# A change to a kernel

A Trainium2 kernel in raw Bass. Each change is traced through the code before it is run; then its result is given, and at the end why.

## The inputs

From the reference program:

~~~python
D_MODEL = 1024
BATCH = 1
SEQ = 512
DEPTH = 1
DEC_BATCH = 8
DEC_SEQ = 1
PAST_LEN = 4096
PAGE_SIZE = 128
MIX_WIDTH = D_MODEL
LRU_WIDTH = MIX_WIDTH // 2
LRU_HEADS = 8
LRU_HEAD_DIM = LRU_WIDTH // LRU_HEADS
CONV_WIDTH = 4
LRU_C = 8.0
MLA_WIDTH = MIX_WIDTH - LRU_WIDTH
MLA_HEADS = 8
QK_NOPE_DIM = 64
QK_ROPE_DIM = 32
QK_HEAD_DIM = QK_NOPE_DIM + QK_ROPE_DIM
V_HEAD_DIM = MLA_WIDTH // MLA_HEADS
Q_LORA_RANK = 256
KV_LORA_RANK = 128
ROPE_THETA = 10000.0
ATTN_SCALE = QK_HEAD_DIM ** -0.5
D_FF = 2816
FFN_CONV_WIDTH = 3
Q_BLOCK = 128
EPS = 1e-6
IN_COLS = 2 * LRU_WIDTH + Q_LORA_RANK + KV_LORA_RANK + QK_ROPE_DIM
IN_SPLITS = (LRU_WIDTH, 2 * LRU_WIDTH, 2 * LRU_WIDTH + Q_LORA_RANK,
             2 * LRU_WIDTH + Q_LORA_RANK + KV_LORA_RANK)
kernel_name = 'hymba_rglru_mla_convffn_adaln_step'
~~~

The reference program's inputs, by name, type and shape:

~~~text
x_prompt: float32 [1, 512, 1024]
x_sample: float32 [8, 1, 1024]
cache_kv_latent: float32 [1, 320, 128, 128]
cache_k_rope: float32 [1, 320, 128, 32]
state_lru_h: float32 [1, 8, 512]
state_lru_conv: float32 [1, 8, 3, 512]
state_ffn_conv: float32 [1, 8, 2, 5632]
page_table: int32 [8, 32]
c_prompt: float32 [1, 1024]
c_sample: float32 [8, 1024]
w_ada: float32 [1, 1024, 6144]
b_ada: float32 [1, 6144]
norm1_g: float32 [1, 1024]
w_in: float32 [1, 1024, 1440]
lru_conv_w: float32 [1, 4, 512]
lru_conv_b: float32 [1, 512]
lru_w_a: float32 [1, 8, 64, 64]
lru_b_a: float32 [1, 512]
lru_w_x: float32 [1, 8, 64, 64]
lru_b_x: float32 [1, 512]
lru_lambda: float32 [1, 512]
q_lora_norm_g: float32 [1, 256]
w_uq: float32 [1, 256, 768]
q_nope_norm_g: float32 [1, 64]
q_rope_norm_g: float32 [1, 32]
kv_lora_norm_g: float32 [1, 128]
k_rope_norm_g: float32 [1, 32]
w_ukv: float32 [1, 128, 1024]
k_nope_norm_g: float32 [1, 64]
lru_out_norm_g: float32 [1, 512]
mla_out_norm_g: float32 [1, 512]
w_o: float32 [1, 1024, 1024]
norm2_g: float32 [1, 1024]
w_up: float32 [1, 1024, 5632]
ffn_conv_w: float32 [1, 3, 5632]
ffn_conv_b: float32 [1, 5632]
w_down: float32 [1, 2816, 1024]
~~~

## The kernel

This version passes the check below. Parts that the changes do not touch are left out, as marked.

~~~python
import math
from contextlib import ExitStack
import concourse.bass as bass
from concourse import mybir
F32 = mybir.dt.float32
FR = mybir.dt.float32r
I32 = mybir.dt.int32
ALU = mybir.AluOpType
ACT = mybir.ActivationFunctionType
AX = mybir.AxisListType
RMAX = bass.bass_isa.ReduceOp.max
P = 128
D = 1024
KT = D // P
NP, NS = 512, 8
T = NP + NS
# ... lines 17 to 25 left out
FF = 2816
FT = FF // P
# ... lines 28 to 33 left out
SCALE = float(QK) ** -0.5
# ... lines 35 to 98 left out
class Steps:
    def __init__(self, eng, sem):
        self.eng, self.sem, self.n, self.base = eng, sem, 0, 0
    def did(self, ins):
        ins.then_inc(self.sem, 1)
        self.n += 1
        return self.base + self.n
    def need(self, v):
        self.eng.wait_ge(self.sem, v)
    def seq(self, ins):
        self.need(self.did(ins))
    def enter(self, i, per):
        self.start, self.base, self.n, self.per = self.n, self.n + i * per, 0, per
    def leave(self, laps):
        assert self.n == self.per, (self.n, self.per)
        self.n, self.base = self.start + laps * self.per, 0
# ... lines 115 to 126 left out
def number_jobs():
    used, jobs, n = [J_COL[0] // 4 + 1, J_ROW[1] // 4 + 1, J_COL[1] // 4 + 1, J_N1 // 4 + 1], {}, 1
    for name in IN_ORDER:
        slot = 3 if name[0] == "r" else n % 3
# ... lines 131 to 133 left out
    for name, slot in PREP_ORDER:
# ... lines 135 to 137 left out
J_IN, USED = number_jobs()
def job(n):
    return n % 4 + 4 * (USED[n % 4] + n // 4)
# ... lines 141 to 149 left out
RB_SIZE = 13200
POFF = [0, P, 3 * P, 6 * P]
# ... lines 152 to 180 left out
        for u in range(NS + 1):
            for name in BANKS[b]:
                if name in OF_FORMER and u > 0 or name in OF_FIRST and u == 0 or name not in OF_FORMER + OF_FIRST and u < NS:
                    at[b][name, u] = len(at[b])
    return at
# ... lines 186 to 200 stand in the diff
            return ctx.enter_context(nc.sbuf_tensor(name, shape, dt))
        def parts_at(name, shape, at):
            size = 4 * math.prod(shape[1:])
            return [nc.alloc_sbuf_tensor_at(f"{name}_{part}", shape, FR, offset=at + n * size) for n, part in enumerate(("high", "low"))]
        def sem(name):
            return ctx.enter_context(nc.semaphore(name))
# ... lines 207 to 210 left out
        xT = sb("xT", [P, KT, T])
        h_at = -(-nc.sbuf_base // 32) * 32
        hT = sb("hT", [P, KT, T])
        sq_at = -(-nc.sbuf_base // 32) * 32
        sq = sb("sq", [P, KT, T])
        rs = sb("rs", [P, T])
        modT = sb("modT", [P, 48, 9])
        gmod = sb("gmod", [P, KT, 9])
        cT = sb("cT", [P, KT, 32])
        small = sb("small", [P, 64])
# ... lines 221 to 224 left out
        UT = sb("UT", [P, 10, 2 * FT])
        FS = sb("FS", [P, 2 * FT, 2 * NS])
        rw_at = -(-nc.sbuf_base // 32) * 32
        RW = sb("RW", [P, 12288])
        rb_at = -(-nc.sbuf_base // 32) * 32
        RB = sb("RB", [P, RB_SIZE])
# ... lines 231 to 234 left out
        ident, ones = C("ident"), C("ones")
        def pr(name, k=0, n=1, rows=(0, P)):
            return par[rows[0]:rows[1], ROWS[name] + k:ROWS[name] + k + n]
# ... lines 238 to 249 left out
        XC, TI, AA, TA, GG = [RB[:, n:n + LT * T].rearrange("p (t n) -> p t n", t=LT) for n in (2092, 4172, 6252, 9040, 11120)]
# ... lines 251 to 269 left out
        QBD = sb("QBD", [P, NS, 4, HEADS])
# ... lines 271 to 275 left out
        ut_free = UT[:, :, :].rearrange("p n m -> p (n m)")
# ... lines 277 to 285 left out
        snd_all = [RB[:, 8336 + 288 * e:8336 + 288 * e + 288] for e in range(2)]
        assert 288 == ALLT * HEADS + GROUP - HEADS and 6256 + 8 * KWW == 8336 and 8336 + 2 * 288 <= 9040
        snd = [x[:, 0:ALLT * HEADS] for x in snd_all]
        srd = [ut_free[:, 0:KTILES * HEADS], RB[:, 12656:12656 + KTILES * HEADS]]
# ... lines 290 to 294 left out
        ktok = RB[:, 4172:6220].rearrange("p (a n) -> p a n", a=4)
        vtok = XX[:, :, 0:HEADS * VD]
        sq_all = sq[:, :, :].rearrange("p k n -> p (k n)")
        qtok = sq_all[:, 0:4 * HEADS * QK].rearrange("p (a n) -> p a n", a=4)
        headq, headk = sq_all[:, 3072:3584], sq_all[:, 3584:4096]
        qs_sq = RW[:, 12096:12288]
# ... lines 301 to 310 stand in the diff
        nm, l_, rl = [prep[:, 720 + 4 * n:724 + 4 * n] for n in range(3)]
        keyT = BD[:, :, :, :].rearrange("p g t n -> p (g t n)")
        hpt = nc.alloc_sbuf_tensor_at("head_probs_turned", [P, 4, NP], F32, offset=bd_at)
        hp = RW[:, 10752:10752 + 10 * P]
        recH = nc.alloc_sbuf_tensor_at("recurrent_high", [P, LT, T], FR, offset=bd_at)
        recL = nc.alloc_sbuf_tensor_at("recurrent_low", [P, LT, T], FR, offset=behind_at)
        assert 2 * LT * P + 3 * T >= LT * T and 5 * 160 + 2 * LW + 720 >= LT * T
        mxH, mxL = parts_at("mixed", [P, LT, T], rb_at)
        mixed_high = [recH[:, k, :] for k in range(LT)] + [mxH[:, k, :] for k in range(LT)]
        mixed_low = [recL[:, k, :] for k in range(LT)] + [mxL[:, k, :] for k in range(LT)]
        hpt_last = sq[:, 0:4, 0:NP]
        woH, woL = parts_at("output_weights", [P, 2, KT, P], rw_at + 4 * 8192)
        first_at = [rw_at + 4 * n for n in (4224, 5248, 6272)]
        woH0, woH1, woL0 = [nc.alloc_sbuf_tensor_at(f"first_output_weights{n}", [P, KT, P], FR, offset=at) for n, at in enumerate(first_at)]
        woL1 = nc.alloc_sbuf_tensor_at("first_output_weights3", [P, KT, P], FR, offset=sq_at + 4 * 3120)
        wo_high = [woH0[:, :, :], woH1[:, :, :]] + [woH[:, m % 2, :, :] for m in range(2, KT)]
        wo_low = [woL0[:, :, :], woL1[:, :, :]] + [woL[:, m % 2, :, :] for m in range(2, KT)]
        woR = [RB[:, n:n + KT * P].rearrange("p (k n) -> p k n", k=KT) for n in (4176, 5200, 6256)]
        n_lat = ALLT * P
        n_kr = 36 * ROPE
        lat = [RW[:, e * n_lat:e * n_lat + KTILES * P].rearrange("p (c d) -> p c d", c=KTILES) for e in (1, 0)]
        kr_ = [RW[:, 2 * n_lat + e * n_kr:2 * n_lat + (e + 1) * n_kr].rearrange("p (c d) -> p c d", c=36) for e in range(2)]
# ... lines 333 to 339 stand in the diff
        assert nc.sbuf_base >= behind_at + 4 * 4 * KT * P
        wup = RW[:, 0:4096].rearrange("p (c k n) -> p c k n", c=2, k=2 * KT)
        wuH, wuL = parts_at("up_weights", [P, 2 * KT, P], rw_at + 4 * 4096)
        wdn = RW[:, 0:2 * FT * P].rearrange("p (c k n) -> p c k n", c=2, k=FT)
        wdH, wdL = zip(parts_at("down_weights0", [P, FT, P], h_at), parts_at("down_weights1", [P, FT, P], rw_at + 4 * 2 * FT * P))
        PIECES = ((0, 3), (3, FT // 2), (FT // 2, FT))
        UW = 2 + T
# ... lines 347 to 353 stand in the diff
        assert 2 * FT * P <= KT * T + 1536
        ps = [ctx.enter_context(nc.psum_tensor(f"ps{i}", [P, 2, 512], F32)) for i in range(4)]
        psum_full = [sem(f"psum_full{i}") for i in range(4)]
        psum_free = [sem(f"psum_free{i}") for i in range(4)]
        def halves(j, rows=(0, P)):
            return ps[j % 4][rows[0]:rows[1], :, 0:H]
        def flat(j):
            return ps[j % 4][:, :, :].rearrange("p a b -> p (a b)")
# ... lines 362 to 368 left out
        s_nsum = sem("squares_added")
        s_ada = [sem(f"w_ada_in{i}") for i in range(4)]
        s_ada2 = [sem(f"w_ada_second_in{i}") for i in range(4)]
        s_hp = sem("h_scaled")
        s_shift = sem("norm1_shift_known")
        s_gain = sem("norm1_gains_known")
# ... lines 375 to 382 left out
        s_sq = sem("squares_done")
        s_rs = sem("rstd_done")
        s_h = sem("normed_done")
# ... lines 386 to 435 left out
        s_sm = sem("decode_score_steps")
        s_d8 = sem("decode_residual_scaled")
        s_pads = sem("conv_pads_cleared")
        s_ut = sem("last_rows_kept")
# ... lines 440 to 445 stand in the diff
        s_mhi = sem("mixed_high")
        s_mlo = sem("mixed_low")
        s_wohi = sem("output_weights_high")
        s_wolo = sem("output_weights_low")
# ... lines 450 to 457 left out
        s_hlo = sem("normed_low")
        s_dec2 = sem("samples_second_normed")
# ... lines 460 to 462 left out
        s_fst = sem("ffn_state_in")
# ... lines 464 to 482 left out
        def full(eng, j, lap=0):
            eng.wait_ge(psum_full[j % 4], j // 4 + 1 + lap)
        def claim(eng, j, lap=0):
            if j // 4 >= 1 or not isinstance(lap, int):
                eng.wait_ge(psum_free[j % 4], j // 4 + lap)
        def free_value(j, lap=0):
            return j // 4 + 1 + lap
# ... lines 490 to 516 left out
        def _(sp):
# ... lines 518 to 523 left out
            def modulation(c, slot, done):
                n, q = c // 4, c % 4
                sp.dma_start(ring[:, slot, :, :], wa[:, 2 * q:2 * q + 2, D * MOD_BLOCK[n]:D * MOD_BLOCK[n] + D]).then_inc(done, 16)
# ... lines 527 to 575 left out
            for a in range(5):
                sp.wait_ge(psum_free[(J_LOUT[a]) % 4], free_value(J_LOUT[a]))
# ... lines 578 to 581 left out
            for a in range(5, 7):
                sp.wait_ge(psum_free[(J_LOUT[a]) % 4], free_value(J_LOUT[a]))
# ... lines 584 to 596 left out
                sp.dma_start(woR[m % 3], wo[:, :, P * m:P * m + P]).then_inc(s_wo[m % 3], 16)
            bfull(sp, "pv", NS)
            wu = t["w_up"].rearrange("l (k p) (g n) -> p (l k) g n", p=P, g=2)
            def up_weights(c, m):
                for g in range(2):
# ... lines 602 to 608 stand in the diff
                for e in range(2):
                    sp.wait_ge(s_wlo, 4 * i + 2 * e - 2)
                    up_weights(e, bass.ds(2 * P * i + P * e, P))
            def last_rows():
                sp.wait_ge(psum_free[J_FT % 4], free_value(J_FT))
# ... lines 614 to 617 left out
            for m in range(KT):
                if m == 1:
                    full(sp, up_job(2 * FT - 1))
# ... lines 621 to 625 left out
            for n in range(4):
                sp.wait_ge(psum_free[J_Y[n] % 4], free_value(J_Y[n]))
                sp.dma_start(t["o_y_p"][0, P * n:P * n + P, 0:D - P], y_tok[n][:, 0:D - P]).then_inc(s_out, 16)
            sp.wait_ge(psum_free[J_YL % 4], free_value(J_YL))
            sp.dma_start(t["o_y_p"].rearrange("b (n p) d -> p (b n) d", p=P)[:, :, D - P:D], y_last).then_inc(s_out, 16)
            sp.wait_ge(psum_free[J_YS % 4], free_value(J_YS))
# ... lines 632 to 635 left out
        def _(pool):
            nc.gpsimd.memset(BD[:, :, :, :], 0.0).then_inc(s_bdz, 1)
            def add_squares(first, n, squares, added):
                for k in range(1, n):
                    pool.wait_ge(s_sq, squares + k + 1)
                    if k > 1:
                        pool.wait_ge(s_nsum, added + k - 1)
                    nc.gpsimd.tensor_tensor(sq[:, first, :], sq[:, first, :], sq[:, first + k, :], ALU.add).then_inc(s_nsum, 1)
# ... lines 644 to 668 left out
            for k in range(1, LT):
                pool.wait_ge(s_sq, KT + 4 + k + 1)
# ... lines 671 to 710 left out
            with pool.Fori(0, FT // 2) as i:
                for e in range(2):
                    for g in range(2):
                        pool.wait_ge(psum_free[(up_job(2 * e + g)) % 4], free_value(up_job(2 * e + g), i))
                        nc.gpsimd.tensor_copy(UT[:, :, bass.ds(FT * g + 2 * i + e, 1)], UU[e][:, g, NP:UW].unsqueeze(2)).then_inc(s_ut, 1)
        @block.tensor
        def _(pe):
            mm = nc.tensor.matmul
            def tr(out, in_, n):
                return nc.tensor.transpose(out, in_, ident[0:n, 0:n])
            def both(j, lhsT, src, start, stop, rows=(0, P), lap=0):
                for h in range(2):
                    last = mm(ps[j % 4][rows[0]:rows[1], h, 0:H], lhsT, src[:, h * H:(h + 1) * H], start=start, stop=stop)
                return last
            def keep_busy(scratch, n):
                for _ in range(n):
                    mm(scratch, ones, cst[:, 0:2 * P], start=True, stop=True)
# ... lines 728 to 732 left out
            last.then_inc(psum_full[J_C % 4], 1)
            def turn_x(k):
# ... lines 735 to 740 left out
                tr(flat(j)[:, NP:T], xs_tok[:, P * k:P * k + P], NS).then_inc(psum_full[j % 4], 1)
            def mod_chunk(n, q, arrived):
# ... lines 743 to 751 left out
                last.then_inc(s_ada_used if q < 3 else psum_full[j % 4], 1)
            def later_chunk(c):
                mod_chunk(2 + c // 4, c % 4, (s_ada2[c % 2], 16 * (c // 2 + 1)))
            def mod_columns(n):
                j = J_COL[n]
                claim(pe, j)
                pe.wait_ge(psum_free[J_ROW[n] % 4], free_value(J_ROW[n]))
                for m in range(2):
                    last = tr(flat(j)[:, P * m:P * m + P], rows_of(n)[:, P * m:P * m + P], P)
                last.then_inc(psum_full[j % 4], 1)
            def norm_sum(j, n, base, first=0):
                claim(pe, j)
                for k in range(n):
                    pe.wait_ge(s_sq, base + k + 1)
                    last = both(j, ones, sq[:, first + k, :], k == 0, k == n - 1)
                last.then_inc(psum_full[j % 4], 1)
# ... lines 768 to 1000 left out
            def new_token_keys():
                bclaim("nk", 0)
                mm(bank("nk")[0:NS, :], kvT[:, NP:T], wkn[:, :], start=True, stop=True).then_inc(is_full("nk"), 1)
            def turn_max(u):
                bclaim("mt", u)
                pe.wait_ge(s_mx, u)
                tr(bank("mt")[0:HEADS, 0:P], mx[(u - 1) % 2], P).then_inc(is_full("mt"), 1)
            def spread_max(u):
                bclaim("mb", u)
                pe.wait_ge(s_am, u)
                mm(bank("mb")[:, 0:HEADS], ones[0:HEADS, :], dmax, start=True, stop=True).then_inc(is_full("mb"), 1)
# ... lines 1012 to 1022 left out
            def transposes(u, g):
# ... lines 1024 to 1032 left out
                tr(kflat(j)[:, 512:512 + P], kr_[e][:, 4 * g:4 * g + 4, :].rearrange("p c d -> p (c d)"), P).then_inc(key_full[j % 3], 1)
# ... lines 1034 to 1086 left out
            def out_products(m, k):
# ... lines 1088 to 1090 left out
                if k == KT - 1:
                    last.then_inc(psum_full[j % 4], 1)
# ... lines 1093 to 1118 left out
            for n in range(NS):
                last = mm(flat(j)[:, HEADS * n:HEADS * n + HEADS], OLR[:, n, :], C("pick", HEADS), start=True, stop=True)
# ... lines 1121 to 1123 left out
            for h in range(HEADS):
                last = mm(flat(j)[VD * (h % 2):VD * (h % 2) + VD, 512 + NS * (h // 2):512 + NS * (h // 2) + NS], wv[:, h, :], OL[:, :, h], start=True, stop=True)
            last.then_inc(psum_full[j % 4], 1)
            recurrent_part(2, (2, 3))
            norm_sum(J_NMLA, LT, KT + 8)
            recurrent_part(3, range(LT))
            for k in range(LT, KT):
                pe.wait_ge(s_mlo, k - LT + 1)
                for m in range(3):
                    out_products(m, k)
# ... lines 1134 to 1156 stand in the diff
                    last.then_inc(psum_full[up_job(2 * e + g) % 4], 1)
# ... lines 1158 to 1177 stand in the diff
                        up_start(e, g, i)
                        for k in range(KT):
                            up_products(e, g, k)
            def first_columns(first):
                pe.wait_ge(s_x2, KT - 1)
                for n in range(first, first + 2):
                    j = J_Y[n]
                    claim(pe, j)
                    for k in range(KT - 1):
                        last = tr(flat(j)[:, P * k:P * k + P], xT[:, k, P * n:P * n + P], P)
                    last.then_inc(psum_full[j % 4], 1)
            for m in range(KT):
                j = J_DOWN[m]
                claim(pe, j)
# ... lines 1192 to 1200 left out
                last.then_inc(psum_full[j % 4], 1)
                if m == 1:
# ... lines 1203 to 1206 left out
                    last.then_inc(psum_full[J_FT % 4], 1)
# ... lines 1208 to 1214 left out
            last.then_inc(psum_full[J_YL % 4], 1)
            tr(flat(J_YS)[0:NS, D - P:D], xT[:, KT - 1, NP:T], P).then_inc(psum_full[J_YS % 4], 1)
        @block.scalar
        def _(act):
            A = nc.scalar.activation
            st = Steps(act, s_act)
            epsc = small[:, 0:1]
            def rstd(j, width, rows=(0, P), lap=0, dst=None):
                full(act, j, lap)
                dst = rs[rows[0]:rows[1], :] if dst is None else dst
                A(two(dst), halves(j, rows), ACT.Ln, bias=epsc[rows[0]:rows[1], :], scale=1.0 / width).then_inc(psum_free[j % 4], 1)
                act.wait_ge(psum_free[j % 4], free_value(j, lap))
# ... lines 1227 to 1232 left out
            A(gmod[:, :, :].rearrange("p k n -> p (k n)"), flat(J_C)[:, 0:72], ACT.Tanh, scale=0.5).then_inc(s_silu, 1)
            nc.scalar.preload_act_table_set("natural_log_exp_and_others")
            for k in range(KT):
                j = J_XT[k]
                act.wait_ge(psum_free[j % 4], free_value(j))
                A(sq[:, k, :], xT[:, k, :], ACT.Square).then_inc(s_sq, 1)
# ... lines 1239 to 1243 left out
            rstd(J_N1, D).then_inc(s_rs, 1)
            in_high(0)
            act.wait_ge(s_shift, 1)
            for k in range(KT):
                act.wait_ge(s_hp, k + 1)
                A(hH[:, k, 0:NP], h1[:, k, 0:NP], ACT.Identity, bias=modT[:, k, 0:1]).then_inc(s_h, 1)
# ... lines 1250 to 1252 left out
            A(small[:, 8:12], small[:, 4:8], ACT.Exp, scale=-1.0).then_inc(s_sp, 1)
            for n in range(2, 6):
                in_high(n)
            def latent(m, dst):
# ... lines 1257 to 1260 left out
                act.wait_ge(psum_free[j % 4], free_value(j))
                A(sq[rows[0]:rows[1], m - 8, :], dst, ACT.Square).then_inc(s_sq, 1)
# ... lines 1263 to 1266 left out
            for g, dst in ((0, TA), (1, TI)):
                for k in range(LT):
                    j = J_GATE[g * LT + k]
                    full(act, j)
                    A(two(dst[:, k, :]), halves(j), ACT.Tanh, bias=small[:, 20 + 4 * g + k:21 + 4 * g + k],
                      scale=0.5).then_inc(psum_free[j % 4], 1)
            for k in range(LT):
                act.wait_ge(psum_free[(J_GATE[k]) % 4], free_value(J_GATE[k]))
# ... lines 1275 to 1280 left out
            for k in range(LT):
                A(TA[:, k, :], TA[:, k, :], ACT.Tanh, bias=small[:, 28 + k:29 + k], scale=small[:, 28 + k:29 + k]).then_inc(s_ta, 1)
# ... lines 1283 to 1285 left out
            rstd(J_NQ, QL, dst=sq[:, 0, :]).then_inc(s_rs, 1)
            latent(11, krT[NOPE:QK, :])
            in_high(9)
            rstd(J_NKV, KV, dst=sq[:, 1, :]).then_inc(s_rs, 1)
# ... lines 1290 to 1299 left out
            rstd(J_KR[0], 1, (NOPE, QK), dst=sq[NOPE:QK, 2, :]).then_inc(s_rs, 1)
            act.wait_ge(s_tiny, 2)
            A(TA[:, :, :], TA[:, :, :], ACT.Exp, scale=0.5).then_inc(s_lru, 1)
# ... lines 1303 to 1307 left out
            def prep_rstd(i, w):
# ... lines 1309 to 1311 left out
                A(r, r, ACT.Exp, scale=-0.5).then_inc(s_prs, 1)
# ... lines 1313 to 1324 left out
            def lru_squares(first):
                for k in range(first, first + 2):
                    A(lru_sq[:, k, :], GG[:, k, :], ACT.Square).then_inc(s_sq, 1)
            gate_branch(3)
            for k in range(LT):
                act.wait_ge(psum_free[J_WIN[LT + k] % 4], free_value(J_WIN[LT + k]))
# ... lines 1331 to 1352 left out
            rstd(J_NLRU, LW).then_inc(s_rs, 1)
# ... lines 1354 to 1363 left out
            def rstd_keys(u):
                e = (u - 1) % 2
                act.wait_ge(s_sqr, KTILES * u)
                A(ssd[e], ssd[e], ACT.Ln, bias=epsc, scale=1.0 / NOPE).then_inc(s_act2, 1)
                act.wait_ge(s_act2, u)
                A(ssd[e], ssd[e], ACT.Exp, scale=-0.5).then_inc(s_drs, 1)
            def probs(u):
                e = (u - 1) % 2
                bfree(act, "mb", u)
                A(snd[e], snd[e], ACT.Exp, scale=SCALE).then_inc(s_dp, 1)
# ... lines 1374 to 1379 left out
            def head_in(u, name, dst, rows):
                bfull(act, name, u)
                if name == "qt":
                    ins = A(dst[0:rows, :], bank(name)[0:rows, :], ACT.Identity, bias=small[0:rows, 1:2], scale=qscale[0:rows, :])
                else:
                    ins = A(dst[0:rows, :], bank(name)[0:rows, :], ACT.Copy)
                ins.then_inc(is_free(name), 1)
            def head_probs(u, name, blocks):
                at = 0
                act.wait_ge(s_nm, 4 * u + PPOS[blocks[-1]] + 1)
                for n in blocks:
                    w = P * (n + 1)
                    ins = A(hp[:, POFF[n]:POFF[n] + w], bank(name)[:, at:at + w], ACT.Exp, bias=nm[:, n:n + 1], scale=SCALE, accum_out=l_[:, n:n + 1])
                    at += w
                ins.then_inc(is_free(name), 1)
# ... lines 1395 to 1401 left out
            def unit(u):
                for g in range(NG):
# ... lines 1404 to 1407 left out
                    for n in range(GT[g]):
# ... lines 1409 to 1432 left out
                        if (g, n) == (6, 2) and u == 0:
                            act.wait_ge(s_new, 1)
                            A(new_rstd, new_rstd, ACT.Ln, bias=epsc[0:NS, :], scale=1.0 / NOPE).then_inc(s_new, 1)
                            act.wait_ge(s_new, 2)
                            A(new_rstd, new_rstd, ACT.Exp, scale=-0.5).then_inc(s_new, 1)
# ... lines 1438 to 1469 left out
            act.wait_ge(psum_free[J_VP % 4], free_value(J_VP))
            for k in range(LT):
                A(sq[:, k, :], hT[:, LT + k, :], ACT.Square).then_inc(s_sq, 1)
            act.wait_ge(s_mix, LT)
            rstd(J_NMLA, LW).then_inc(s_rs, 1)
# ... lines 1475 to 1477 left out
            def up_high(c, g, loads, before=None, lap=0):
                act.wait_ge(s_wup[c], 32 * loads)
                if before is not None:
                    full(act, before, lap)
                A(wuH[:, KT * g:KT * g + KT, :], wup[:, c, KT * g:KT * g + KT, :], ACT.Copy).then_inc(s_whi, 1)
            for k in range(KT):
                if k + 4 < KT:
# ... lines 1485 to 1500 stand in the diff
                full(act, j, i)
                A(two(UU[e % 2][:, g, 2:UW]), halves(j), ACT.Copy).then_inc(psum_free[j % 4], 1)
            def down_high(m):
                act.wait_ge(s_wdn[m % 2], 16 * (m // 2 + 1))
                full(act, up_job(2 * FT - 1) if m < 2 else J_DOWN[m - 2])
# ... lines 1506 to 1509 left out
                    A(wdH[m % 2][:, a:b, :], wdn[:, m % 2, a:b, :], ACT.Copy).then_inc(s_whi, 1)
            def mlp(i, e, left):
                m = 2 * i + e
                if left >= 1:
# ... lines 1514 to 1520 stand in the diff
                    evacuate(m + 1, i, e + 1, 0)
# ... lines 1522 to 1529 stand in the diff
            mlp(FT // 2 - 1, 1, 0)
            for m in range(1, KT):
                down_high(m)
                if m == 3:
                    full(act, J_FT)
                    A(ft_tok, flat(J_FT)[0:4 * FT, 0:5 * P], ACT.Copy).then_inc(psum_free[J_FT % 4], 1)
            for n in (1, 3):
                j = J_Y[n]
                full(act, j)
                A(y_tok[n][:, 0:D - P], flat(j)[:, 0:D - P], ACT.Copy).then_inc(psum_free[j % 4], 1)
            full(act, J_YS)
            A(y_tok[4][0:NS, :], flat(J_YS)[0:NS, :], ACT.Copy).then_inc(psum_free[J_YS % 4], 1)
        @block.vector
        def _(dve):
            V = nc.vector
            st = Steps(dve, s_dve)
            MUL, ADD, SUB = ALU.mult, ALU.add, ALU.subtract
            def copy_out(j, dst, src, ready=None):
                full(dve, j)
                V.tensor_copy(dst, src).then_inc(psum_free[j % 4], 1)
                dve.wait_ge(psum_free[j % 4], free_value(j))
# ... lines 1551 to 1553 left out
            def mod_columns(n):
# ... lines 1555 to 1557 left out
                for b in range(2):
                    ins = V.tensor_tensor(modT[:, m + b:m + 8:2, :], turned[:, b, :, 0:9],
                                          pr("b_ada", m, 8)[:, b:8:2].unsqueeze(2).to_broadcast([P, 4, 9]), ADD)
                    st.did(ins) if b == 0 else ins.then_inc(psum_free[j % 4], 1)
# ... lines 1562 to 1569 left out
            V.scalar_tensor_tensor(cT[:, :, 0:9], gmod[:, :, :], 1.0, cT[:, :, 0:9], ADD, MUL).then_inc(psum_free[J_C % 4], 1)
            def add_square(k):
                dve.wait_ge(s_sq, k + 1)
                if k > 1:
                    dve.wait_ge(s_n1, k - 1)
                V.tensor_tensor(sq[:, 0, :], sq[:, 0, :], sq[:, k, :], ADD).then_inc(s_n1, 1)
            for k in range(KT):
                j = J_XT[k]
                full(dve, j)
                V.tensor_copy(xT[:, k, :], flat(j)[:, 0:T]).then_inc(psum_free[j % 4], 1)
# ... lines 1580 to 1589 left out
            dve.wait_ge(psum_free[J_COL[0] % 4], free_value(J_COL[0]))
            V.scalar_tensor_tensor(gmod[:, :, :], modT[:, KT:2 * KT, :], 1.0,
                                   pr("norm1_g", 0, KT).unsqueeze(2).to_broadcast([P, KT, 9]), ADD, MUL).then_inc(s_gain, 1)
            dve.wait_ge(s_gain, 1)
            def scaled_input(k):
                V.scalar_tensor_tensor(h1[:, k, 0:NP], xT[:, k, 0:NP], gmod[:, k, 0:1], rs[:, 0:NP], MUL, MUL).then_inc(s_hp, 1)
            def input_low(k):
                dve.wait_ge(s_h, k + 1)
                V.scalar_tensor_tensor(h1L[:, k, 0:NP], h1[:, k, 0:NP], modT[:, k, 0:1], hH[:, k, 0:NP].bitcast(F32), ADD, SUB).then_inc(s_hlo, 1)
            def in_low(n):
                dve.wait_ge(s_wihi, n + 1)
                V.tensor_tensor(wiL[:, n, :, :], RA[:, n, :, :], wiH[:, n, :, :].bitcast(F32), SUB).then_inc(s_wilo, 1)
            dve.wait_ge(s_rs, 1)
            dec = h1[:, :, NP:T]
# ... lines 1604 to 1613 left out
            dve.wait_ge(psum_free[J_COL[1] % 4], free_value(J_COL[1]))
# ... lines 1615 to 1617 left out
            V.tensor_tensor(h1L[:, :, NP:T], dec, hH[:, :, NP:T].bitcast(F32), SUB).then_inc(s_dec, 1)
# ... lines 1619 to 1625 left out
            V.tensor_tensor(small[:, 4:8], small[:, 36:40], lam, ALU.max).then_inc(s_sp, 1)
# ... lines 1627 to 1643 left out
            V.tensor_scalar(small[:, 24:28], pr("lru_b_x", 0, 4), 0.5, None, MUL).then_inc(s_sp, 1)
            full(dve, J_WIN[0])
            pads = st.did(V.memset(XX[:, :, 0:3], 0.0))
            for k in range(LT):
# ... lines 1648 to 1650 left out
                dve.wait_ge(psum_free[j % 4], free_value(j))
# ... lines 1652 to 1662 left out
            dec, tmp = XC[:, :, NP:T], AA[:, :, 0:NS]
            for tap in range(4):
# ... lines 1665 to 1668 left out
                ins = V.tensor_tensor(dec, tmp, other, ADD)
                if tap < 3:
                    st.seq(ins)
                else:
                    ins.then_inc(s_xc, 4)
# ... lines 1674 to 1676 left out
            V.tensor_scalar(gdiag, C("ident", QK, (NOPE, QK))[:, NOPE:QK], pr("gq", 0, 1, (NOPE, QK)), None, MUL).then_inc(s_gdiag, 1)
# ... lines 1678 to 1819 left out
            for n in range(4):
                rows = slice(ROPE * n, ROPE * n + ROPE)
                ins = V.tensor_copy(QBD[rows, :, n, :], src[rows, :, :])
                st.did(ins) if n < 3 else ins.then_inc(psum_free[J_SPREAD % 4], 1)
            st.need(st.n)
            dve.wait_ge(psum_free[J_SPREAD % 4], free_value(J_SPREAD))
# ... lines 1826 to 1847 left out
            def shift(u):
                e = (u - 1) % 2
                bfull(dve, "mb", u)
                V.tensor_tensor(by_key(snd[e]), by_key(snd[e]), bank("mb")[:, 0:HEADS].unsqueeze(1).to_broadcast([P, ALLT, HEADS]), SUB).then_inc(is_free("mb"), 1)
# ... lines 1852 to 1876 left out
            def turned_probs(u, name, blocks):
                bfull(dve, name, u)
                at = 0
                for n in blocks:
                    w = P * (n + 1)
                    ins = V.tensor_copy((hpt if u < NS - 1 else hpt_last)[:, 0:n + 1, P * n:P * n + P], bank(name)[:, at:at + w].rearrange("p (a n) -> p a n", n=P))
                    st.did(ins) if n != blocks[-1] else ins.then_inc(is_free(name), 1)
# ... lines 1884 to 1949 left out
            def low_part(k):
                dve.wait_ge(s_mhi, k - LT + 1)
                V.tensor_tensor(mixed_low[k], hT[:, k, :], mixed_high[k].bitcast(F32), SUB).then_inc(s_mlo, 1)
            def out_low(m):
                dve.wait_ge(s_wohi, m - 1)
                V.tensor_tensor(wo_low[m], woR[m % 3], wo_high[m].bitcast(F32), SUB).then_inc(s_wolo, 1)
# ... lines 1956 to 1964 left out
            dve.wait_ge(s_rs, 6)
            for k in range(LT + 1):
                if k < LT:
                    V.scalar_tensor_tensor(hT[:, LT + k, :], hT[:, LT + k, :], pr("mla_out_norm_g", k), rs[:, :], MUL, MUL).then_inc(s_mix, 1)
                if k > 0:
                    low_part(LT + k - 1)
            def residual(j, m, gate, done, nth):
                g = modT[:, gate + m, 0:1]
                full(dve, j)
                b0, b1 = ps[j % 4][:, 0, 0:H], ps[j % 4][:, 1, 0:NP - H]
                V.tensor_tensor(d8[:, m, :], ps[j % 4][:, 1, NP - H:H], modT[:, gate + m, 1:9], MUL).then_inc(s_d8, 1)
                v = st.did(V.scalar_tensor_tensor(xT[:, m, 0:H], b0, g, xT[:, m, 0:H], MUL, ADD))
                V.scalar_tensor_tensor(xT[:, m, H:NP], b1, g, xT[:, m, H:NP], MUL, ADD).then_inc(psum_free[j % 4], 1)
                dve.wait_ge(s_d8, nth)
                st.need(v)
                dve.wait_ge(psum_free[j % 4], free_value(j))
                V.tensor_tensor(xT[:, m, NP:T], xT[:, m, NP:T], d8[:, m, :], ADD).then_inc(done, 1)
            def up_low(c, g, nth):
# ... lines 1983 to 2024 stand in the diff
                    V.tensor_tensor(wdL[m % 2][:, a:b, :], wdn[:, m % 2, a:b, :],
                                    wdH[m % 2][:, a:b, :].bitcast(F32), SUB).then_inc(s_wlo, 1)
            def mlp(i, e, left):
                m = 2 * i + e
                if left >= 1:
                    up_low(1 - e, 1, 2 * m + 4)
                else:
                    down_low(0)
                for g in range(2):
                    j = up_job(2 * e + g)
                    dve.wait_ge(psum_free[j % 4], free_value(j, i))
                    u, cv = UU[e][:, g, :], CV[g]
                    w = [fpar[:, bass.ds(2 * FT * n + FT * g + m, 1)] for n in range(4)]
                    fs = FS[:, bass.ds(FT * g + m, 1), :].rearrange("p o (b r) -> p (o b) r", r=2)
                    st.did(V.tensor_scalar(cv[:, 0:NP], u[:, 0:NP], w[0], w[3], MUL, ADD))
                    st.seq(V.tensor_scalar(cv[:, NP:T], fs[:, :, 0], w[0], w[3], MUL, ADD))
                    st.did(V.scalar_tensor_tensor(cv[:, 0:NP], u[:, 1:1 + NP], w[1], cv[:, 0:NP], MUL, ADD))
                    st.seq(V.scalar_tensor_tensor(cv[:, NP:T], fs[:, :, 1], w[1], cv[:, NP:T], MUL, ADD))
                    st.seq(V.scalar_tensor_tensor(cv[:, :], u[:, 2:2 + T], w[2], cv[:, :], MUL, ADD))
                dve.sem_inc(s_cv, 1)
                if left >= 2:
                    up_low(e, 0, 2 * m + 5)
                dve.wait_ge(s_ge, m + 1)
                st.seq(V.tensor_tensor(CV[0], CV[0], GE, MUL))
                hi, lo = [x[:, bass.ds(m, 1), :].rearrange("p o n -> p (o n)") for x in (actH, actL)]
                st.seq(V.tensor_copy(hi, CV[0]))
                V.tensor_tensor(lo, CV[0], hi.bitcast(F32), SUB).then_inc(s_hid, 1)
# ... lines 2052 to 2063 stand in the diff
            for m in range(KT):
                if m == KT - 1:
                    for n in (0, 2):
                        j = J_Y[n]
                        full(dve, j)
                        V.tensor_copy(y_tok[n][:, 0:D - P], flat(j)[:, 0:D - P]).then_inc(psum_free[j % 4], 1)
                residual(J_DOWN[m], m, 5 * KT, s_x2, KT + m + 1)
                if m + 2 < KT:
                    down_low(m + 2)
            full(dve, J_YL)
            V.tensor_copy(y_last, flat(J_YL)[:, 0:4 * P].rearrange("p (n d) -> p n d", n=4)).then_inc(psum_free[J_YL % 4], 1)
# ... lines 2075 to 2101 left out
~~~

## The check

Each version is built for the chip and then run in the instruction-level simulator with its race detector on. The run must end, and the outputs must be finite and agree with the reference within bounds. A version can fail by a data race, a semaphore race, a deadlock, NaN or inf, wrong values, a read of memory that it has not written, or a refusal by the build. The simulator fills memory that was never written with NaN and refuses most reads of bytes that still belong to an earlier tile. The race detector takes semaphore waits and drains, with what follows from them, as order. Queue order serves between TensorE's matmuls and transposes, except in the row-tile case below; on another engine it does not order a compute instruction's write after an earlier compute instruction's read, whatever the distance. It also counts as data races, when nothing orders them, two engines on one PSUM bank and 32-partition quadrant, reads included; two matmuls from different row tiles of one tiling mode into one bank and quadrant; and two Pool instructions in which different Q7 cores both read or both write the same 16 partitions, the cores being counted from each operand's start partition. A wait on an engine's compute instruction covers its earlier compute instructions. Most reads of SBUF or PSUM bytes last written under another tensor's name are refused, padding included.

## Change 1, to the kernel above

~~~diff
--- before.py
+++ after.py
@@ -186,15 +186,19 @@
 BJ = bank_jobs()
 J_VP, J_NMLA = job(3), job(7)
 J_WO = [job(n) for n in (0, 1, 2, 11, 4, 5, 6, 8)]
-J_N2, J_FST = job(9), job(10)
-UP0 = KT + 4
-DOWN0 = UP0 + 2 * FT
-J_FT = job(DOWN0 + 2)
-J_DOWN = [job(DOWN0 + m + (m >= 2)) for m in range(KT)]
-J_Y = [job(DOWN0 + KT + n) for n in (1, 2, 3, 5)]
-J_YL, J_YS = job(DOWN0 + KT + 4), job(DOWN0 + KT + 6)
+J_N2, J_FST = job(19), job(15)
+BY_MLP = [n + m for n, m in zip(USED, (3, 2, 2, 5))]
 def up_job(n):
-    return job(UP0 + n)
+    slot = (n + 1) % 4
+    return slot + 4 * (BY_MLP[slot] + n // 4)
+DOWN0 = 2 * FT
+J_FT = up_job(DOWN0 + 2)
+J_DOWN = [up_job(DOWN0 + m + (m >= 2)) for m in range(KT)]
+J_Y = [up_job(DOWN0 + KT + n) for n in (1, 2, 3, 5)]
+J_YL, J_YS = up_job(DOWN0 + KT + 4), up_job(DOWN0 + KT + 6)
+XW = T + 12
+XH = XW // 2
+HR = 5
 def build(nc, t):
     with ExitStack() as ctx:
         def sb(name, shape, dt=F32):
@@ -301,10 +305,15 @@
         query_sq = RW[:, 11328:12096]
         key_sq = [RW[:, 11328:11840], RB[:, 8336:8848]]
         lru_sq = hT[:, LT:KT, :]
+        c_free = cT[:, :, :].rearrange("p k n -> p (k n)")
+        gs = c_free[:, 0:KT * NS].rearrange("p (k n) -> p k n", n=NS)
+        gsr = c_free[:, KT * NS:2 * KT * NS].rearrange("p (k n) -> p k n", n=NS)
+        dshift = c_free[:, 2 * KT * NS:3 * KT * NS].rearrange("p (k n) -> p k n", n=NS)
         ropes = [fs_free[:, 320:576], ut_free[:, 0:256]]
         qs = RB[:, 8848:9040]
         rr = [fs_free[:, 576 + 16 * e:592 + 16 * e] for e in range(2)]
         d8_all = d8[:, :, :].rearrange("p k n -> p (k n)")
+        shifts_up = d8_all[:, 0:18]
         gdiag, gq8 = d8_all[NOPE:QK, 0:ROPE], d8_all[0:NOPE, :].rearrange("p (h n) -> p h n", h=HEADS)
         qscale = small[:, 48:49]
         hmax, dmax = small[0:HEADS, 49:50], small[0:HEADS, 50:50 + HEADS]
@@ -333,7 +342,14 @@
         sb("hidden_tail", [P, max(8, (rb_at + 4 * 2 * FT * T - nc.sbuf_base) // 4)])
         hH, hL = parts_at("normed", [P, KT, T], h_at)
         actH, actL = parts_at("hidden", [P, FT, T], rb_at)
-        h2 = RB[:, 2 * FF:2 * FF + KT * T].rearrange("p (k n) -> p k n", k=KT)
+        xH0 = nc.alloc_sbuf_tensor_at("gained_high", [P, KT - 1, XW], FR, offset=h_at)
+        xH1 = nc.alloc_sbuf_tensor_at("gained_high_last", [P, 1, XW], FR, offset=rb_at + 4 * 7280)
+        xL0 = nc.alloc_sbuf_tensor_at("gained_low", [P, KT, XW], FR, offset=rb_at + 4 * (RB_SIZE - KT * XW))
+        x_high = [xH0[:, k, :] for k in range(KT - 1)] + [xH1[:, 0, :]]
+        x_low = [xL0[:, k, :] for k in range(KT)]
+        h2 = RB[:, 4160:4160 + HR * T].rearrange("p (k n) -> p k n", k=HR)
+        scaled_up = RB[:, 4160 + HR * T:4160 + (HR + 1) * T]
+        assert 4160 + (HR + 1) * T == 7280 and 7280 + XW <= 7816 and 7816 + NS * P <= RB_SIZE - KT * XW and (KT - 1) * XW <= KT * T
         h1 = RB[:, 6252:6252 + 2 * LT * T].rearrange("p (k n) -> p k n", k=KT)
         h1L = nc.alloc_sbuf_tensor_at("input_low", [P, KT, T], FR, offset=rw_at + 4 * 4096)
         wiH, wiL = parts_at("input_weights", [P, 2, KT, P], behind_at)
@@ -347,7 +363,7 @@
         UU = [RW[:, 8192 + 2 * UW * e:8192 + 2 * UW * (e + 1)].rearrange("p (g n) -> p g n", g=2) for e in range(2)]
         CV = [RW[:, 8192 + 4 * UW + T * g:8192 + 4 * UW + T * (g + 1)] for g in range(2)]
         GE = RW[:, 8192 + 4 * UW + 2 * T:8192 + 4 * UW + 3 * T]
-        fs_tok = RB[0:4 * FT, 0:NS * P].rearrange("p (b c) -> p b c", b=NS)
+        fs_tok = RB[0:4 * FT, 7816:7816 + NS * P].rearrange("p (b c) -> p b c", b=NS)
         y_tok = [RB[:, D * n:D * n + D] for n in range(5)]
         y_last = RB[:, 0:4 * D].rearrange("p (n d) -> p n d", n=4)[:, :, D - P:D]
         ft_tok = sq[0:4 * FT, :, :].rearrange("p k n -> p (k n)")[:, 1536:1536 + 5 * P]
@@ -440,6 +456,11 @@
         s_wv = sem("value_weights_in")
         s_qbd = sem("decode_rope_queries_done")
         s_x1 = sem("x1_done")
+        s_xhi = sem("gained_high")
+        s_xlo = sem("gained_low")
+        s_xs = sem("gained_samples")
+        s_xused = sem("gained_used")
+        s_first = sem("first_up_scaled")
         s_wup = [sem(f"w_up_in{e}") for e in range(2)]
         s_whi = sem("mlp_weights_high")
         s_wlo = sem("mlp_weights_low")
@@ -602,7 +623,6 @@
                     sp.dma_start(wup[:, c, KT * g:KT * g + KT, :], wu[:, :, g, m]).then_inc(s_wup[c], 16)
             for m in range(2):
                 up_weights(m, bass.ds(P * m, P))
-            full(sp, J_WO[KT - 1])
             sp.dma_start(fs_tok, t["state_ffn_conv"].rearrange("l b r (m c) -> (l r m) b c", c=P)).then_inc(s_fst, 16)
             wd = t["w_down"].rearrange("l (k p) n -> p (l k) n", p=P)
             with sp.Fori(1, FT // 2) as i:
@@ -1134,23 +1154,17 @@
             for k in range(LT, KT):
                 out_products(3, k)
             for m in range(4, KT):
+                if m == 6:
+                    claim(pe, J_FST)
+                    pe.wait_ge(s_fst, 16)
+                    for b in range(NS):
+                        c = 512 * (b // 4) + 4 * FT * (b % 4)
+                        last = tr(flat(J_FST)[:, c:c + 4 * FT], fs_tok[:, b, :], 4 * FT)
+                    last.then_inc(psum_full[J_FST % 4], 1)
                 claim(pe, J_WO[m])
                 out_weights(m)
                 for k in range(KT):
                     out_products(m, k)
-            claim(pe, J_N2)
-            pe.wait_ge(s_nsum, KT - 2)
-            both(J_N2, ones, sq[:, 0, :], True, False)
-            pe.wait_ge(s_sq, 2 * KT + 12)
-            both(J_N2, ones, sq[:, KT - 1, :], False, True).then_inc(psum_full[J_N2 % 4], 1)
-            j = J_FST
-            claim(pe, j)
-            keep_busy(flat(j)[:, 768:1024], 4)
-            pe.wait_ge(s_fst, 16)
-            for b in range(NS):
-                c = 512 * (b // 4) + 4 * FT * (b % 4)
-                last = tr(flat(j)[:, c:c + 4 * FT], fs_tok[:, b, :], 4 * FT)
-            last.then_inc(psum_full[j % 4], 1)
             def up_products(e, g, k):
                 last = three(up_job(2 * e + g), wuH, wuL, KT * g + k, hH, hL, k, k == 0, k == KT - 1)
                 if k == KT - 1:
@@ -1158,20 +1172,40 @@
             def up_start(e, g, i):
                 claim(pe, up_job(2 * e + g), i)
                 pe.wait_ge(s_wlo, 4 * i + 2 * e + g + 1)
+            def first_products(g, k):
+                j = up_job(g)
+                for n, (w, x) in enumerate(((wuH, x_high[k]), (wuH, x_low[k]), (wuL, x_high[k]))):
+                    for h in range(2):
+                        last = mm(ps[j % 4][:, h, 0:XH], w[:, KT * g + k, :], x[:, h * XH:(h + 1) * XH],
+                                  start=(k == 0 and n == 0), stop=(k == KT - 1 and n == 2))
+                if k == KT - 1:
+                    last.then_inc(psum_full[j % 4], 1)
+                return last
             up_start(0, 0, 0)
+            for k in range(KT):
+                pe.wait_ge(s_xlo, k + 1)
+                if k in (0, 4, KT - 1):
+                    pe.wait_ge(s_xs, 1 + (0, 4, KT - 1).index(k))
+                first_products(0, k)
+                if k == 1:
+                    claim(pe, J_N2)
+                    pe.wait_ge(s_nsum, KT - 2)
+                    both(J_N2, ones, sq[:, 0, :], True, False)
+                if k == 2:
+                    pe.wait_ge(s_sq, 2 * KT + 12)
+                    both(J_N2, ones, sq[:, KT - 1, :], False, True).then_inc(psum_full[J_N2 % 4], 1)
             up_start(0, 1, 0)
-            pe.wait_ge(s_dec2, 1)
+            for k in range(KT):
+                last = first_products(1, k)
+                if k < KT - 1:
+                    last.then_inc(s_xused, 1)
+            up_start(1, 0, 0)
             for k in range(KT):
                 pe.wait_ge(s_hlo, KT + k + 1)
-                up_products(0, 0, k)
-                if k >= KT // 2:
-                    up_products(0, 1, k - KT // 2)
-            for k in range(KT // 2, KT):
-                up_products(0, 1, k)
-            for g in range(2):
-                up_start(1, g, 0)
-                for k in range(KT):
-                    up_products(1, g, k)
+                up_products(1, 0, k)
+            up_start(1, 1, 0)
+            for k in range(KT):
+                up_products(1, 1, k)
             with pe.Fori(1, FT // 2) as i:
                 for e in range(2):
                     for g in range(2):
@@ -1485,16 +1519,24 @@
                     out_high(k + 4)
                 act.wait_ge(s_x1, k + 1)
                 A(sq[:, k, :], xT[:, k, :], ACT.Square).then_inc(s_sq, 1)
+                A(x_high[k][:, 0:NP], xT[:, k, 0:NP], ACT.Identity, bias=small[:, 1:2], scale=gmod[:, k, 0:1]).then_inc(s_xhi, 1)
                 if k == 3:
                     bfull(act, "pv", NS)
                     up_high(0, 0, 1)
                     up_high(0, 1, 1)
             act.wait_ge(s_mix, 2 * LT)
             rstd(J_N2, D).then_inc(s_rs, 1)
-            for k in range(KT):
+            def first_evacuate(g):
+                j = up_job(g)
+                act.wait_ge(s_first, g + 1)
+                A(UU[0][:, g, 2:2 + NP], scaled_up[:, 0:NP], ACT.Identity, bias=shifts_up[:, 9 * g:9 * g + 1]).then_inc(psum_free[j % 4], 1)
+            def normed_high(k):
                 act.wait_ge(s_hp, KT + k + 1)
-                A(hH[:, k, 0:NP], h2[:, k, 0:NP], ACT.Identity, bias=modT[:, 3 * KT + k, 0:1]).then_inc(s_h, 1)
-            act.wait_ge(s_pads, 2)
+                if k < KT - 1:
+                    act.wait_ge(s_xused, k + 1)
+                else:
+                    full(act, up_job(1))
+                A(hH[:, k, :], h2[:, k % HR, :], ACT.Identity, bias=modT[:, 3 * KT + k, 0:1]).then_inc(s_h, 1)
             def evacuate(m, i, e, g):
                 act.wait_ge(s_cvfree, m + 1)
                 j = up_job(2 * e + g)
@@ -1514,7 +1556,7 @@
                     up_high(1 - e, 1, i + 1 + e, up_job(2 * e + 1), i)
                 else:
                     down_high(0)
-                evacuate(m, i, e, 1)
+                first_evacuate(1) if isinstance(i, int) and m == 0 else evacuate(m, i, e, 1)
                 if left >= 2:
                     up_high(e, 0, i + 2, up_job(2 * e + 2), i)
                 if left >= 1:
@@ -1522,8 +1564,14 @@
                 act.wait_ge(s_cv, m + 1)
                 A(GE, CV[1], ACT.Gelu_apprx_tanh).then_inc(s_ge, 1)
             up_high(1, 0, 1, up_job(0))
-            evacuate(0, 0, 0, 0)
-            with act.Fori(0, FT // 2 - 1) as i:
+            normed_high(0)
+            act.wait_ge(s_pads, 2)
+            first_evacuate(0)
+            for k in range(1, KT):
+                normed_high(k)
+            mlp(0, 0, 2)
+            mlp(0, 1, 2)
+            with act.Fori(1, FT // 2 - 1) as i:
                 mlp(i, 0, 2)
                 mlp(i, 1, 2)
             mlp(FT // 2 - 1, 0, 1)
@@ -1983,42 +2031,80 @@
                 dve.wait_ge(s_whi, nth)
                 V.tensor_tensor(wuL[:, KT * g:KT * g + KT, :], wup[:, c, KT * g:KT * g + KT, :],
                                 wuH[:, KT * g:KT * g + KT, :].bitcast(F32), SUB).then_inc(s_wlo, 1)
+            st.seq(V.tensor_scalar(gmod[:, :, :], modT[:, 4 * KT:5 * KT, :], 1.0, None, ADD))
+            V.tensor_tensor(gmod[:, :, :], gmod[:, :, :], pr("norm2_g", 0, KT).unsqueeze(2).to_broadcast([P, KT, 9]), MUL).then_inc(s_gain, 1)
+            dve.wait_ge(s_gain, 2)
+            def gained_low(k):
+                dve.wait_ge(s_xhi, k + 1)
+                V.scalar_tensor_tensor(x_low[k][:, 0:NP], xT[:, k, 0:NP], gmod[:, k, 0:1], x_high[k][:, 0:NP].bitcast(F32), MUL, SUB).then_inc(s_xlo, 1)
+            def gained_samples(a, b):
+                dve.wait_ge(s_x1, b)
+                hi = xH0[:, a:b, :] if b < KT else xH1[:, :, :]
+                lo = xL0[:, a:b, :]
+                shift = modT[:, 3 * KT + a:3 * KT + b, :]
+                st.did(V.tensor_copy(hi[:, :, T:T + 9], shift))
+                st.did(V.tensor_copy(hi[:, :, T + 9:XW], shift[:, :, 0:3]))
+                st.did(V.tensor_tensor(dshift[:, a:b, :], shift[:, :, 1:9], shift[:, :, 0:1].to_broadcast([P, b - a, NS]), SUB))
+                st.seq(V.tensor_tensor(gs[:, a:b, :], xT[:, a:b, NP:T], gmod[:, a:b, 1:9], MUL))
+                st.seq(V.tensor_copy(hi[:, :, NP:T], gs[:, a:b, :]))
+                st.did(V.tensor_tensor(lo[:, :, T:T + 9], shift, hi[:, :, T:T + 9].bitcast(F32), SUB))
+                st.did(V.tensor_tensor(lo[:, :, T + 9:XW], shift[:, :, 0:3], hi[:, :, T + 9:XW].bitcast(F32), SUB))
+                V.tensor_tensor(lo[:, :, NP:T], gs[:, a:b, :], hi[:, :, NP:T].bitcast(F32), SUB).then_inc(s_xs, 1)
             for m in range(KT):
                 residual(J_WO[m], m, 2 * KT, s_x1, m + 1)
                 if m + 4 < KT:
                     out_low(m + 4)
+                if m > 0:
+                    gained_low(m - 1)
                 if m == 4:
+                    gained_samples(0, 4)
                     up_low(0, 0, 1)
                     up_low(0, 1, 2)
-            st.seq(V.tensor_scalar(gmod[:, :, :], modT[:, 4 * KT:5 * KT, :], 1.0, None, ADD))
-            st.seq(V.tensor_tensor(gmod[:, :, :], gmod[:, :, :], pr("norm2_g", 0, KT).unsqueeze(2).to_broadcast([P, KT, 9]), MUL))
-            dve.wait_ge(s_rs, 7)
-            def scaled(k):
-                V.scalar_tensor_tensor(h2[:, k, 0:NP], xT[:, k, 0:NP], gmod[:, k, 0:1], rs[:, 0:NP], MUL, MUL).then_inc(s_hp, 1)
-            def normed_low(k):
-                dve.wait_ge(s_h, KT + k + 1)
-                V.scalar_tensor_tensor(hL[:, k, 0:NP], h2[:, k, 0:NP], modT[:, 3 * KT + k, 0:1], hH[:, k, 0:NP].bitcast(F32), ADD, SUB).then_inc(s_hlo, 1)
-            dec = h2[:, :, NP:T]
-            scaled(0)
-            st.seq(V.tensor_tensor(dec, xT[:, :, NP:T], rs[:, NP:T].unsqueeze(1).to_broadcast([P, KT, NS]), MUL))
-            st.seq(V.tensor_tensor(dec, dec, gmod[:, :, 1:9], MUL))
-            st.seq(V.tensor_tensor(dec, dec, modT[:, 3 * KT:4 * KT, 1:9], ADD))
-            scaled(1)
-            st.seq(V.tensor_copy(hH[:, :, NP:T], dec))
-            V.tensor_tensor(hL[:, :, NP:T], dec, hH[:, :, NP:T].bitcast(F32), SUB).then_inc(s_dec2, 1)
-            for k in range(KT):
-                normed_low(k)
-                if k + 2 < KT:
-                    scaled(k + 2)
-            full(dve, J_FST)
-            for h in range(2):
-                ins = V.tensor_copy(FS[:, :, NS * h:NS * h + NS].rearrange("p m n -> p n m"),
-                                    ps[J_FST % 4][:, h, 0:2 * FT * NS].rearrange("p (n m) -> p n m", n=NS))
-                st.did(ins) if h == 0 else ins.then_inc(psum_free[J_FST % 4], 1)
-            dve.wait_ge(psum_free[J_FST % 4], free_value(J_FST))
+                if m == 5:
+                    full(dve, J_FST)
+                    for h in range(2):
+                        ins = V.tensor_copy(FS[:, :, NS * h:NS * h + NS].rearrange("p m n -> p n m"),
+                                            ps[J_FST % 4][:, h, 0:2 * FT * NS].rearrange("p (n m) -> p n m", n=NS))
+                        st.did(ins) if h == 0 else ins.then_inc(psum_free[J_FST % 4], 1)
+                    dve.wait_ge(psum_free[J_FST % 4], free_value(J_FST))
+                if m == 6:
+                    gained_samples(4, KT - 1)
+            gained_samples(KT - 1, KT)
+            gained_low(KT - 1)
             for e in range(2):
                 V.memset(UU[e][:, :, 0:2], 0.0).then_inc(s_pads, 1)
             dve.sem_inc(s_cvfree, 2)
+            def scaled(k):
+                V.scalar_tensor_tensor(h2[:, k % HR, 0:NP], xT[:, k, 0:NP], gmod[:, k, 0:1], rs[:, 0:NP], MUL, MUL).then_inc(s_hp, 1)
+            def scaled_samples(k):
+                V.tensor_tensor(h2[:, k % HR, NP:T], gsr[:, k, :], dshift[:, k, :], ADD)
+            def normed_low(k):
+                dve.wait_ge(s_h, KT + k + 1)
+                V.scalar_tensor_tensor(hL[:, k, :], h2[:, k % HR, :], modT[:, 3 * KT + k, 0:1], hH[:, k, :].bitcast(F32), ADD, SUB).then_inc(s_hlo, 1)
+            def first_scaled(g):
+                j = up_job(g)
+                full(dve, j)
+                if g == 1:
+                    dve.wait_ge(psum_free[up_job(0) % 4], free_value(up_job(0)))
+                st.did(V.tensor_copy(shifts_up[:, 9 * g:9 * g + 9], ps[j % 4][:, 1, T - XH:T + 9 - XH]))
+                st.did(V.tensor_tensor(scaled_up[:, 0:XH], ps[j % 4][:, 0, 0:XH], rs[:, 0:XH], MUL))
+                st.seq(V.tensor_tensor(scaled_up[:, XH:T], ps[j % 4][:, 1, 0:T - XH], rs[:, XH:T], MUL))
+                V.tensor_tensor(UU[0][:, g, 2 + NP:2 + T], scaled_up[:, NP:T], shifts_up[:, 9 * g + 1:9 * g + 9], ADD).then_inc(s_first, 1)
+            dve.wait_ge(s_rs, 7)
+            st.seq(V.tensor_tensor(gsr[:, :, :], gs[:, :, :], rs[:, NP:T].unsqueeze(1).to_broadcast([P, KT, NS]), MUL))
+            for k in range(HR):
+                scaled_samples(k)
+                scaled(k)
+                if k == 2:
+                    first_scaled(0)
+                    up_low(1, 0, 3)
+            for k in range(KT):
+                normed_low(k)
+                if 0 < k <= KT - HR:
+                    dve.wait_ge(s_hlo, KT + k)
+                    scaled_samples(k - 1 + HR)
+                    scaled(k - 1 + HR)
+            first_scaled(1)
             def down_low(m):
                 for n, (a, b) in enumerate(PIECES):
                     dve.wait_ge(s_whi, 2 * FT + 3 * m + n + 1)
@@ -2052,12 +2138,13 @@
                 dve.wait_ge(s_hid, m + 1)
                 dve.wait_ge(s_ut, 2 * m + 2)
                 dve.sem_inc(s_cvfree, 1)
-            up_low(1, 0, 3)
-            with dve.Fori(0, FT // 2 - 1) as i:
-                st.enter(i, 24)
+            mlp(0, 0, 2)
+            mlp(0, 1, 2)
+            with dve.Fori(1, FT // 2 - 1) as i:
+                st.enter(i - 1, 24)
                 mlp(i, 0, 2)
                 mlp(i, 1, 2)
-            st.leave(FT // 2 - 1)
+            st.leave(FT // 2 - 2)
             mlp(FT // 2 - 1, 0, 1)
             mlp(FT // 2 - 1, 1, 0)
             down_low(1)
~~~

### Trace

1. Hunks in order.
 - Job numbering: `J_N2 = job(19)`, `J_FST = job(15)`, `BY_MLP`, `up_job` rotated by one slot; XW=532, XH=266, HR=5.
 - New views: `gs`, `gsr`, `dshift` in cT; `shifts_up` in d8.
 - New storage: `xH0` over hT, `xH1` and `xL0` in RB; h2 becomes five rows, plus `scaled_up`. `fs_tok` moves to RB 7816.
 - Five new semaphores.
 - SP: the wait on `J_WO[KT-1]` before the state load goes.
 - PE: state transposes move to m==6; `first_products` for up jobs 0 and 1; J_N2 inside that loop.
 - ACT: `x_high` writes, `first_evacuate`, `normed_high`, mlp(0,·) peeled.
 - DVE: gains computed earlier, `gained_*`, `first_scaled`, ring of five, mlp(0,·) peeled, Fori from 1.

2. Job numbers. Is each slot's sequence gapless? Jobs n: J_VP 3, J_NMLA 7, J_WO 0,1,2,11,4,5,6,8, FST 15, N2 19. Slot 0 has 0,4,8 (three), slot 1 has 1,5 (two), slot 2 has 2,6 (two), slot 3 has 3,7,11,15,19 (five). That equals `(3, 2, 2, 5)`. `up_job(n)` gives one job per slot for every four n, so `lap` still adds one. up_job(0..3) sit in slots 1,2,3,0; their predecessors are J_WO[5], J_WO[6], J_N2, J_WO[7]. The tail jobs 44..58 keep their order, each slot rotated by one.

3. Bytes (in floats). mxH/mxL fill RB 0..4160. h2 is 4160..6760, `scaled_up` ..7280, xH1 7280..7812, fs_tok 7816..8840, xL0 8944..13200. The asserts hold: 4160+6·520=7280, 8840≤8944, 7·532=3724≤4160. Offsets 4·7280 and 4·8944 are multiples of 32. No new SBUF is added.

4. Does the earlier `fs_tok` load land on live bytes? RB 7816..8840 meets `snd` at 8336..8912. The load follows `bfull(sp, "pv", NS)`, the same gate after which `wup` overwrites RW 0..4096, where the last sample's `lat` lies. The last sample's products, which take latents and probabilities, are therefore behind that gate if the existing load is sound. The pv producer is left out. woR ends at 7280 and mxL at 4160, so the removed wait, needed for RB 0:1024, has nothing left there to protect.

5. FST. PE at m==6 claims slot 3 after residual(3) frees J_WO[3], waits s_fst 16, and transposes before J_WO[6]. DVE reads it at m==5 after residual(5), so PE reaches it without needing that DVE step. Then J_N2's `claim` waits for FST's free, given by DVE at m==5. No cycle. FS earlier held `ropes`/`rr`, over before J_WO[0] completes.

6. ACT writes `x_high[k]` over hT after `s_x1` k+1. J_WO[0] needed all `s_mlo`, so `low_part` has finished reading hT. gmod is ordered: `dve.wait_ge(s_gain, 2)` precedes residual(0), whose s_x1 ACT waits on. gained_low(m-1) waits s_xhi m, while ACT at k=m-1 needs only s_x1 m; at k=3 the write comes before `bfull(act...)`. out_high's waits are left out; the DVE loop already depended on out_high(m+4) through out_low.

7. Is every column of x_high and x_low written under its own name? Columns 0..511 by ACT / gained_low, 512..519, 520..528 and 529..531 by gained_samples over rows 0..3, 4..6, 7 (`hi = xH1` when b=8). All are covered. PE at k=0,4,7 waits s_xs 1,2,3 and s_xlo k+1. Inside gained_samples the two `st.seq` calls settle the shift copies, dshift and gs before the lo writes. xL0 overlies old buffers (qs, srd[1] and GG among them), whose results fed the mixed parts before J_WO[0].

8. Arithmetic. The second half bank holds columns 266..531, so shift columns 520..528 are at 254..262: `T - XH` =254. `scaled_up` = W(gx)·rs; prompt adds shifts_up[9g], samples add 9g+1..9g+8. modT column 0 is the prompt. For later chunks h2 samples are gsr+shift_s−shift_0, and the bias restores shift_0. Correct. Each matmul is 266 fp32 wide, within a bank.

9. Overwriting x_high by hH. hH[k] covers 520k..520k+520 and meets xH0 rows k−1 and k. `act.wait_ge(s_xused, k + 1)` means first_products(1,k) is done, hence also the g=0 pass; matmuls complete in program order by the Trainium skill's TensorE page. k=7 uses full(up_job(1)). DVE's reads of x_high precede s_xlo, s_xs. Ordered.

10. h2 ring. scaled(5) at k=1 writes slot 0: normed_low(1) was preceded by s_h, ACT's read of row 0 being earlier, and `dve.wait_ge(s_hlo, KT + k)` =9 covers normed_low(0). k=2,3 do rows 6,7. scaled_samples has no increment but precedes scaled's s_hp on the same engine. hL lies over sq; s_rs 7 follows J_N2's reads. h2 over woR: out_low and out_high reads reach DVE through s_wolo, PE, J_N2, s_rs.

11. first_scaled. g=0: full(up_job(0)), needing s_xlo 8 and s_xs 3, both issued before. ACT waits s_first, then frees. g=1 rewrites scaled_up after psum_free of up_job(0), so ACT's read is over. shifts_up over d8: residual(7)'s read is behind `s_x1` 8 in gained_samples. Slot 1 is not reclaimed before ACT's free, which follows DVE's PSUM reads. Pool's UT copies wait the same free and see the DVE sample columns.

12. Could the engines wait on each other? ACT: up_high(1,0) after full(up_job(0)); normed_high(0) needs scaled(0) and s_xused 1, and PE's g=1 waits only s_wlo 2 and J_WO[6]'s free. first_evacuate(0) needs first_scaled(0), issued by DVE at k==2 before normed_low(0). DVE up_low(1,0,3) needs that up_high. PE's up_start(1,0,0) needs J_N2 freed and s_wlo 3. s_wlo 4 comes from mlp(0,0), after up_high(1,1) with full(up_job(1)). All progress.

13. Step counting: mlp uses 12 steps, two make 24; laps 1..9 are nine, `enter(i - 1, 24)`, `leave(FT // 2 - 2)` =9. ACT's range 1..9 and the peeled m=0,1 cover 20 trips. UU[0], CV overlay woH/woL; DVE's memsets follow s_x1 8, hence PE's last read. actL[0] at 11440 overlies xL0, behind full(up_job(1)).

14. cT reuse: PE's modulation reads come before modT is known; the exact lines are left out. Riskiest new access is hH over x_high, closed by `s_xused`; next is fs_tok, closed by the pv gate as far as printed. No fault was found, so the forecast is a pass.

Verdict before the run: it passes the check (chance of passing: 76 in 100).

### Result

The version passed the check. It also gave the right result on a Trainium2 chip.

## Why change 1 passed

A near version failed with a data race:

~~~text
RaceCondition: Single-core race (core 0)
WRITE(RB) without proper synchronization with prior op READ(RB) which is DVE instruction #880, but this WRITE is only synchronized with DVE instructions through #873.
[cut]
~~~

From that version to this one:

~~~diff
--- before.py
+++ after.py
@@ -306,7 +306,8 @@
         key_sq = [RW[:, 11328:11840], RB[:, 8336:8848]]
         lru_sq = hT[:, LT:KT, :]
-        gs = ut_free[:, 0:KT * NS].rearrange("p (k n) -> p k n", n=NS)
-        gsr = ut_free[:, KT * NS:2 * KT * NS].rearrange("p (k n) -> p k n", n=NS)
-        dshift = ut_free[:, 2 * KT * NS:3 * KT * NS].rearrange("p (k n) -> p k n", n=NS)
+        c_free = cT[:, :, :].rearrange("p k n -> p (k n)")
+        gs = c_free[:, 0:KT * NS].rearrange("p (k n) -> p k n", n=NS)
+        gsr = c_free[:, KT * NS:2 * KT * NS].rearrange("p (k n) -> p k n", n=NS)
+        dshift = c_free[:, 2 * KT * NS:3 * KT * NS].rearrange("p (k n) -> p k n", n=NS)
         ropes = [fs_free[:, 320:576], ut_free[:, 0:256]]
         qs = RB[:, 8848:9040]
@@ -2100,7 +2101,8 @@
             for k in range(KT):
                 normed_low(k)
-                if k + HR < KT:
-                    scaled_samples(k + HR)
-                    scaled(k + HR)
+                if 0 < k <= KT - HR:
+                    dve.wait_ge(s_hlo, KT + k)
+                    scaled_samples(k - 1 + HR)
+                    scaled(k - 1 + HR)
             first_scaled(1)
             def down_low(m):
~~~

The easiest place to break is the `h2` ring. With `HR = 5`, row k+5 is written into the slot `h2[:, k % HR, :]` that `normed_low(k)` reads, both on DVE. The check states that queue order there does not order a write after an earlier read. The Trainium skill's VectorE page also says that a DRAIN is not a data-visibility fence.

What keeps it right is `dve.wait_ge(s_hlo, KT + k)`. At k=1 it waits for 9, which means `normed_low(0)` is complete, and only then does DVE write row 5 into slot 0. Rows 6 and 7 follow at 10 and 11. ACT's read of the slot is covered by the `s_h` wait in `normed_low`.

The near version wrote row k+HR straight after `normed_low(k)` with no wait. Its message, a WRITE(RB) against DVE read #880 with synchronization only through #873, fits that. The message does not name the writer, but the numbers give the pair: the last `st.seq` of `first_scaled(0)` comes seven DVE instructions before `normed_low(0)`, as #873 comes before #880, so the read is `normed_low(0)` and the write right behind it is `scaled_samples(5)`.

The other differing lines moved `gs`, `gsr` and `dshift` from UT to cT. The message names RB, so it says nothing of them. By the code, Pool's first UT copies write float 176, inside the old `dshift` row 6, with nothing ordering them against `scaled_samples(6)` (not run).

The trace in hindsight. Step 10 decided it: it found the slot reuse on DVE and closed it with `s_hlo` = 9, exactly what the near version lacked.

Step 9's "meets xH0 rows k−1 and k" fails at the ends: k=0 meets only row 0, and k=7 starts at 3640 and meets only row 6, which ends at 3724, because xH0 has seven rows. The ordering it claims still holds. Step 6's "over hT" is true only for k=0 to 6, because `x_high[7]` is `xH1` in RB; its ordering holds too.

Steps 4, 6 and 14 rested partly on left-out lines: the pv producer, `out_high`'s waits and the modulation reads of cT. The pass settles these for the simulator; the chip's right result is one further run.

To carry over. When a buffer becomes a ring of fewer slots, check that each rewrite of a slot waits on the completion of every earlier read of it, including reads by the same VectorE queue.
